# A layer of recurrent mixing, gated convolution and top-two expert feed-forward

A Trainium2 kernel in raw Bass, and a series of changes to it. Each change is traced through the code, then its result is given.

The kernel carries 264 tokens, 256 of a sequence and 8 single-step samples, through recurrent mixing, a dense feed-forward, a convolution module and a mixture of eight experts. Each engine runs its own program, and named semaphores order every hand-over; the sync queue streams weights from DRAM into slots of one SBUF arena. For the experts, the tensor engine computes logits for three token tiles listed in `TOK`, and the vector engine picks two experts per token in `msk`. Matmuls over `msk` give each token its rank within its expert and the count `cnt`. Each job then gathers up to 96 tokens through the one-hot `sel`, runs the expert in eleven slices, and scatters the result back through the gated `selg`.

## The inputs

The reference program's inputs, by name, type and shape:

~~~text
x_prompt: float32 [1, 256, 1024]
x_sample: float32 [8, 1, 1024]
state_wkv: float32 [1, 8, 16, 64, 64]
state_shift: float32 [1, 8, 1024]
state_conv: float32 [1, 8, 30, 1024]
c_prompt: float32 [1, 1024]
c_sample: float32 [8, 1024]
ada_w: float32 [2, 1024, 6144]
ada_b: float32 [2, 6144]
norm_mix_g: float32 [2, 1024]
norm_ffn_g: float32 [2, 1024]
rw_mu: float32 [1, 6, 1024]
rw_wr: float32 [1, 1024, 1024]
rw_wk: float32 [1, 1024, 1024]
rw_wv: float32 [1, 1024, 1024]
rw_wo: float32 [1, 1024, 1024]
rw_w0: float32 [1, 1024]
rw_w1: float32 [1, 1024, 64]
rw_w2: float32 [1, 64, 1024]
rw_a0: float32 [1, 1024]
rw_a1: float32 [1, 1024, 64]
rw_a2: float32 [1, 64, 1024]
rw_g1: float32 [1, 1024, 128]
rw_g2: float32 [1, 128, 1024]
rw_kk: float32 [1, 1024]
rw_ka: float32 [1, 1024]
rw_rk: float32 [1, 16, 64]
rw_lnx_g: float32 [1, 1024]
rw_lnx_b: float32 [1, 1024]
cv_pw1_w: float32 [1, 1024, 2048]
cv_pw1_b: float32 [1, 2048]
cv_dw_w: float32 [1, 31, 1024]
cv_dw_b: float32 [1, 1024]
cv_ln_g: float32 [1, 1024]
cv_ln_b: float32 [1, 1024]
cv_pw2_w: float32 [1, 1024, 1024]
cv_pw2_b: float32 [1, 1024]
ffn_w1: float32 [1, 1024, 2816]
ffn_w3: float32 [1, 1024, 2816]
ffn_w2: float32 [1, 2816, 1024]
moe_router_w: float32 [1, 1024, 8]
moe_router_b: float32 [1, 8]
moe_w1: float32 [1, 8, 1024, 1408]
moe_w3: float32 [1, 8, 1024, 1408]
moe_w2: float32 [1, 8, 1408, 1024]
final_g: float32 [1024]
final_ada_w: float32 [1024, 2048]
final_ada_b: float32 [2048]
~~~

## The kernel

This version passes the check below. Parts that the changes do not touch are left out, as marked.

~~~python
from contextlib import ExitStack
import concourse.bass as bass
from concourse import mybir
F32 = mybir.dt.float32
I32 = mybir.dt.int32
ALU = mybir.AluOpType
ACT = mybir.ActivationFunctionType
AX = mybir.AxisListType.X
D = 1024
NB = D // 128
SEQ = 256
NS = 8
T = SEQ + NS
NC = 1 + NS
C = 64
NCH = SEQ // C
CW = 31
TAPS = 18
NG = 1
NV = 6
NF = 22
NE = 8
FE = 11
CAP = 96
NJ = NE + (2 * T) // CAP
BIG = 4096.0
RMS_EPS, LN_EPS, GN_EPS = 1e-6, 1e-5, 64e-5
DECAY = -0.6065306597126334
PCOL, _n = {}, 0
for _name, _w in (("ada_b", 112), ("norm_mix_g", 16), ("norm_ffn_g", 16), ("mu", 48), ("w0", 8), ("a0", 8),
                  ("kk", 8), ("ka", 8), ("rk", 8), ("lnx_g", 8), ("lnx_b", 8), ("pw1_b", 16), ("dw_b", 8),
                  ("ln_g", 8), ("ln_b", 8), ("pw2_b", 8), ("final_g", 8), ("dw", NB * CW)):
    PCOL[_name] = _n
    _n += _w
NPAR = _n
SLOT = 2048
MSLOT = 3 * D
# ... lines 38 to 51 left out
def build(nc, io):
    ctx = ExitStack()
    with ctx:
        arena = ctx.enter_context(nc.sbuf_tensor("arena", [128, 53100], F32))
        top = [0]
        def at(off, *shape):
            n = 1
            for s in shape:
                n *= s
            v = arena[:, off:off + n]
            if len(shape) == 2:
                v = v.rearrange("p (a b) -> p a b", a=shape[0])
            if len(shape) == 3:
                v = v.rearrange("p (a b c) -> p a b c", a=shape[0], b=shape[1])
            return v
        def keep(*shape):
            n = 1
            for s in shape:
                n *= s
            v = at(top[0], *shape)
            top[0] += n
            return v
# ... lines 74 to 77 left out
        ident = keep(128)
        ones = keep(128)
        bdones = keep(128)
        m_su = keep(128)
# ... lines 82 to 90 left out
        gain = keep(NB, NC)
        smt = keep(2, NB, NS)
        eps = keep(4)
        csil = keep(NB, NC)
# ... lines 95 to 97 left out
        tri = keep(128)
        iota_c = keep(CAP)
        iota_e = keep(NE)
        eidx = keep(16)
        shb = keep(NB, NC)
        shf = keep(NB, NS)
        rwt = keep(NB, NE)
        rbr = keep(NE)
# ... lines 106 to 124 left out
        sp0 = ck + 1024 * 19
        smp = at(sp0, 6 * NB, NS)
        sst = [at(sp0 + 384 + 512 * n, NS, C) for n in range(2)]
        sq1, sq2, sq3 = (at(sp0 + 384 + 1024 + 512 * n, NS, C) for n in range(3))
        ecl = at(sp0 + 384 + 2560, NB, NCH)
        assert sp0 + 384 + 2560 + 32 <= 53100
# ... lines 131 to 143 left out
        zz = at(cvb + NB * (SEQ + CW - 1), NB, T)
        cbuf = at(cvb + NB * (SEQ + CW - 1) + 2112, NB * NS, CW)
        cprd = at(cvb + NB * (SEQ + CW - 1) + 2112 + NB * NS * CW, NB * NS, CW)
        gtap = at(cvb + NB * (SEQ + CW - 1) + 2112 + 2 * NB * NS * CW, 2, SEQ)
        glf = at(cvb, 2, T)
        gl = at(r2e, 2, T)
        NDG = (NF * T - 2 * T) // 128
        diag = at(r2e + 2 * T, NDG, 128)
        ring3 = [at(base + MSLOT * n, MSLOT) for n in range(FE)]
        mo = base + FE * MSLOT
        htm = at(mo, 3, D)
        he = at(mo + 3072, FE, CAP)
        sel = at(mo + 3072 + 1056, 3, CAP)
        selg = at(mo + 3072 + 1056 + 288, 3, CAP)
        selt = at(mo + 3072 + 1056 + 576, T)
        yout = at(mo + 3072 + 1056 + 576 + 264, D)
        mt0 = mo + 3072 + 1056 + 576 + 264 + 1024
        lg = at(mt0, 3, NE)
        sc1 = at(mt0 + 24, 3, NE)
        sc2 = at(mt0 + 48, 3, NE)
        oh1 = at(mt0 + 72, 3, NE)
        oh2 = at(mt0 + 96, 3, NE)
        msk = at(mt0 + 120, 3, NE)
        jr = at(mt0 + 144, 3, NJ + 1)
        jg = at(mt0 + 144 + 42, 3, NJ + 1)
# ... lines 169 to 177 left out
        mx = at(mt0 + 564, 6)
        silm = at(mt0 + 644, 2, CAP)
        assert mt0 + 644 + 192 <= 53100, mt0 + 964
        jobi = ctx.enter_context(nc.sbuf_tensor("jobi", [1, 8], I32))
        bank = [ctx.enter_context(nc.psum_tensor(f"bank{n}", [128, 512], F32)) for n in range(8)]
        SEMS = """consts masks c_in csil par_in x_in lora_in shift_in conv_in router_in ada_mm ada_row ada_tr ada_ev
# ... lines 184 to 187 left out
            tap_g tapped_g diag conv_mm conv_ev ln_mean ln_centered ln_square ln_root ln_scaled z_ready logits
            tokmajor tok_ev ranks_in ranked sel selg gath xe_ev w13 sil hev job y_ev sel_t selt_ev scat
            scat_ev curr curg x_job diff ediff joblist y_out shift_o wkv_o conv_o shb_ready table dve_chain
            pool_chain""".split()
        sems = {name: ctx.enter_context(nc.semaphore(name)) for name in SEMS}
        S = sems.__getitem__
        slot_in = [ctx.enter_context(nc.semaphore(f"slot_in{n}")) for n in range(12)]
        mslot_in = [ctx.enter_context(nc.semaphore(f"mslot_in{n}")) for n in range(FE)]
        cfull = [ctx.enter_context(nc.semaphore(f"chunk_bank_full{n}")) for n in range(4)]
        pfull = [ctx.enter_context(nc.semaphore(f"out_bank_full{n}")) for n in range(2)]
        pfree = [ctx.enter_context(nc.semaphore(f"out_bank_free{n}")) for n in range(2)]
        def wait(eng, name, val):
            if not (isinstance(val, int) and val <= 0):
                eng.wait_ge(sems[name], val)
# ... lines 202 to 210 left out
        def pc(name, b, n=1):
            o = PCOL[name] + b
            return par[:, o:o + n]
        HEAD = """M MT X- q NT q P2 P2T q SA- q QBT U2 q P4 P4T q Y- q S- q QKT q U3
            q P8 sample_a q Btm U4 q Ktm q Vtm q T4 q W q sample_b U5 sample_a q T5 q W2 q U6 sample_b q""".split()
        STEPS, quarter, n_sa, n_sb = [], 4 * 6, 0, 0
        def ada_quarter():
            nonlocal quarter
            STEPS.append(("ada" if quarter % 4 == 3 else "quarter", quarter // 4, quarter % 4))
            quarter += 1
# ... lines 221 to 240 left out
        GORD = [st_[1:] for st_ in STEPS if st_[0] == "prod"]
        GK = {key: k for k, key in enumerate(GORD)}
        LAST = {"M": "P", "MT": "M64", "S": "S0"}
        def gbank(c, nm):
            k = GK[c, nm]
            return bank[2 + k % 4], k % 4, k // 4 + 1
        def gfree(c, nm):
            k = GK[c, nm] - 4
            if k < 0:
                return None
            c, nm = GORD[k]
            return "e_" + LAST.get(nm, nm), c + 1 + (nm == "S")
        PORD = []
        for nm, k in (("lw1", 1), ("la1", 1), ("lg1", 1), ("w", NB), ("a", NB), ("k", NB), ("r", 4), ("kks", NB), ("r", NB),
                      ("v", 4), ("bon", NB), ("v", NB), ("smp", 3 * NB), ("g2", NB), ("gnm", NB), ("gnb", NB), ("wo", NB),
                      ("up", NF), ("down", NB), ("pw1", NB), ("pw2", NB)):
            PORD += [(nm, n) for n in range(k) if (nm, n) not in PORD]
        PK = {key: k for k, key in enumerate(PORD)}
        def pbank(key):
            k = PK[key]
            return bank[k % 2], k % 2, k // 2 + 1
        def pwait_full(eng, key):
            eng.wait_ge(pfull[pbank(key)[1]], pbank(key)[2])
        def pwait_taken(eng, key):
            eng.wait_ge(pfree[pbank(key)[1]], pbank(key)[2])
        def consumed(eng, key):
            kind, n = key
            if kind == "ada":
                eng.wait_ge(S("ada_mm"), n + 1)
            elif kind == "rkv":
                pwait_full(eng, ("krv"[n // 4], 2 * (n % 4) + 1))
            elif kind in ("wo", "pw2"):
                pwait_full(eng, (kind, 2 * n + 1))
            elif kind == "g2":
                pwait_full(eng, ("g2", NB - 1))
            elif kind == "up":
                eng.wait_ge(S("ff_up"), n + 1)
            elif kind == "pw1":
                eng.wait_ge(S("glu_mm"), n + 1)
            elif kind == "down":
                pwait_full(eng, ("down", n // 2))
        DIAGS = sorted({CW * m for m in range(NB - NV)} | {q for q in range(NDG, CW * (NB - NV), NDG)})
        TAPS_V = []
        for n in range(NG, NV, 2):
            TAPS_V += [(n + q, w) for w in range(CW) for q in range(min(2, NV - n))]
        TAP_AT = {t: k for k, t in enumerate(TAPS_V)}
        SCAT = (6, 2, 3, 7)
        TOK = [(t * (T // 3), (t + 1) * (T // 3)) for t in range(3)]
        block = ctx.enter_context(nc.Block())
        @block.sync
        def _(sp):
            sp.dma_start(csil[:, :, :], io["c"]).then_inc(S("c_in"), 16)
            for n, (key, w, s) in enumerate(plan):
                if before[n]:
                    consumed(sp, before[n])
                if n == n_first:
                    sp.wait_ge(cfull[gbank(NCH - 1, "S")[1]], gbank(NCH - 1, "S")[2])
                dst, _, _ = piece_of[key]
                src = io[key[0]] if key[0] == "g2" else io[key[0]][key[1]]
                sp.dma_start(dst, src).then_inc(slot_in[s], 16)
                if n == 1:
                    sp.dma_start(par, io["par"]).then_inc(S("par_in"), 16)
                if n == 3:
                    sp.dma_start(x[:, :, :], io["x"]).then_inc(S("x_in"), 16)
                if n == 7:
                    sp.dma_start(shf[:, :, :], io["shift"]).then_inc(S("shift_in"), 16)
                    sp.dma_start(lo1[:, :, :], io["lo1"]).then_inc(S("lora_in"), 16)
                    sp.dma_start(lo2, io["lo2"]).then_inc(S("lora_in"), 16)
                if key == ("up", 8):
                    pwait_taken(sp, ("wo", NB - 1))
                    sp.dma_start(cbuf[:, :, 0:CW - 1], io["conv"]).then_inc(S("conv_in"), 16)
                    sp.dma_start(rwt[:, :, :], io["rw"]).then_inc(S("router_in"), 16)
                    sp.dma_start(rbr[0:1, :], io["rb"]).then_inc(S("router_in"), 16)
            last = {s: key for key, w, s in plan}
            for f in range(FE):
                for s in range(12):
                    if s * SLOT < (f + 1) * MSLOT and f * MSLOT < (s + 1) * SLOT:
                        consumed(sp, last[s])
                if (f + 1) * MSLOT > 12 * SLOT:
                    pwait_full(sp, ("pw2", NB - 1))
                    sp.wait_ge(S("conv_o"), 32)
                sp.dma_start(ring3[f], io["moe"][f]).then_inc(mslot_in[f], 16)
            def stream(expert, j):
                for f in range(FE):
                    sp.wait_ge(S("job"), (j - 1) * FE + f + 1)
                    sp.dma_start(ring3[f], io["moe"][bass.ds(expert * FE + f, 1), :, :]
                                 .rearrange("a p n -> (a p) n")).then_inc(mslot_in[f], 16)
            with sp.Fori(1, NE) as j:
                stream(j, j)
            sp.wait_ge(S("joblist"), 1)
            extra = sp.value_load(jobi[0:1, 0:1], min_val=0, max_val=NJ - NE)
            with sp.If(extra > 0):
                with sp.Fori(0, extra) as m:
                    expert = sp.value_load(jobi[0:1, bass.ds(m + 1, 1)], min_val=0, max_val=NE - 1)
                    stream(expert, m + NE)
            for n in range(NB):
                sp.wait_ge(S("hadd"), 4 * NB + n + 1)
                sp.wait_ge(S("hsamp"), 5)
                sp.dma_start(io["y"][:, n, :], scr[:, n, :]).then_inc(S("y_out"), 16)
            sp.wait_ge(S("y_out"), 16 * NB)
            sp.wait_ge(S("shift_o"), 16)
            sp.wait_ge(S("wkv_o"), 16)
            sp.wait_ge(S("s_out"), 16 * NB)
            sp.wait_ge(S("conv_o"), 32)
        @block.tensor
        def _(pe):
            def arrived(key):
                dst, s, v = piece_of[key]
                pe.wait_ge(slot_in[s], v)
                return dst
            def pstart(key):
                b, i, u = pbank(key)
                if u > 1:
                    pe.wait_ge(pfree[i], u - 1)
                return b
            def pdone(key, ins):
                ins.then_inc(pfull[pbank(key)[1]], 1)
# ... lines 358 to 378 left out
            def channel_sum(src, ready, blocks=range(NB), b=bank[7]):
                for z, k in enumerate(blocks):
                    ready(k)
                    ins = pe.matmul(b[:, 128:128 + T], ones, src[:, k, :], start=(z == 0), stop=(z == NB - 1))
                ins.then_inc(S("norm_sum"), 1)
            def squares(i):
                return lambda k: pe.wait_ge(S("square"), NB * (i - 1) + k + 1)
            def modulated(i):
                def ready(k):
                    pe.wait_ge(S("hadd"), NB * (i - 1) + k + 1)
                    if k == 0:
                        pe.wait_ge(S("hsamp"), i)
                return ready
            def dense(nm, keyf, rhs, blocks=range(NB), ready=None):
                for n in blocks:
                    b = pstart((nm, n))
                    w = arrived(keyf(n // 2)).rearrange("p (o k c) -> p o k c", o=2, k=NB)
                    for k in range(NB):
                        if ready and n == 0:
                            ready(k)
                        ins = pe.matmul(b[:, 0:T], w[:, n % 2, k, :], rhs(k), start=(k == 0), stop=(k == NB - 1))
                    pdone((nm, n), ins)
            def heads_sum(nm, src):
                for n in range(NB):
                    b = pstart((nm, n))
                    pdone((nm, n), pe.matmul(b[:, 0:T], bdones, src[:, n, :], start=True, stop=True))
# ... lines 405 to 446 left out
            NEED = {
# ... lines 448 to 451 left out
            def tiles(c, nm):
                i = c % 2
                a, b, k, r = (v[:, :, C * c:C * c + C] for v in (btt, att, ktt, rt))
                return {
                    "M": [(a, b)], "MT": [(b, a)], "NT": [(k, a)], "QBT": [(b, r)], "QKT": [(k, r)],
                    "P2": [(pt_, p_)], "P2T": [(p_, pt_)], "U2": [(pp_, uu[i])], "P4": [(ppt, pp_)],
                    "P4T": [(pp_, ppt)], "U3": [(p4_, uu[i])], "P8": [(p4t, p4_)], "U4": [(pp_, uu[i])],
                    "W": [(m32, tt_)], "U5": [(ww_, uu[i])], "W2": [(m64, tt_)], "U6": [(ww_, uu[i])],
                    "X": [(a, s0st), (nt[i], vtm[i])], "SA": [(uu[i], xst)],
                    "Y": [(s0st, r), (sast, qbt[i]), (vtm[i], qkt[i])], "S": [(btm[i], sast), (ktm[i], vtm[i])]}[nm]
            def turned(c, nm):
                b, k, v = (v[:, :, C * c:C * c + C] for v in (att, ktt, vt))
                return {"Btm": b, "Ktm": k, "Vtm": v, "T4": uu[c % 2], "T5": uu[c % 2]}.get(nm)
# ... lines 465 to 553 left out
                    q = CW * m + w
                    if w == 0 or q in DIAGS:
                        pe.wait_ge(S("diag"), sum(d <= q for d in DIAGS))
                    ins = pe.matmul(bank[2 + m][:, 0:SEQ], diag[:, q % NDG, :], upad[:, NV + m, w:w + SEQ],
                                    start=(w == 0), stop=(w == CW - 1))
                ins.then_inc(S("conv_mm"), 1)
            pe.wait_ge(S("conv_done"), 1)
            def convolved(k):
                if k < NG:
                    pe.wait_ge(S("tap_g"), (k + 1) * CW)
                elif k < NV:
                    pe.wait_ge(S("tap"), TAP_AT[k, CW - 1] + 1)
                else:
                    pe.wait_ge(S("conv_ev"), k - NV + 1)
            channel_sum(zz, convolved, list(range(NG, NV - 2)) + list(range(NV, NB)) + list(range(NG)) + [NV - 2, NV - 1])
            channel_sum(scr, lambda k: pe.wait_ge(S("ln_square"), k + 1))
            dense("pw2", lambda m: ("pw2", m), lambda k: zz[:, k, :], ready=lambda k: pe.wait_ge(S("z_ready"), k + 1))
            channel_sum(scr, squares(4))
            pe.wait_ge(S("router_in"), 32)
            ready = modulated(4)
            pwait_taken(pe, ("pw2", NB - 1))
            pwait_taken(pe, ("pw2", NB - 2))
            for t, (a, b_) in enumerate(TOK):
                o = bank[0][0:b_ - a, 16 * t:16 * t + NE]
                for k in range(NB):
                    if t == 0:
                        ready(k)
                    pe.matmul(o, h[:, k, 1 + a:1 + b_], rwt[:, k, :], start=(k == 0), stop=False)
                ins = pe.matmul(o, ones[0:1, 0:b_ - a], rbr[0:1, :], start=False, stop=True)
            ins.then_inc(S("logits"), 1)
            for t, (a, b_) in enumerate(TOK):
                for g in range(2):
                    q = 2 * t + g
                    wait(pe, "tok_ev", q - 1)
                    for j in range(4):
                        ins = pe.transpose(bank[2 + q % 2][0:b_ - a, 128 * j:128 * j + 128],
                                           h[:, 4 * g + j, 1 + a:1 + b_], ident)
                    ins.then_inc(S("tokmajor"), 1)
            pe.wait_ge(S("ranks_in"), 1)
            for t, (a, b_) in enumerate(TOK):
                o = bank[0][0:b_ - a, 64 + 16 * t:64 + 16 * t + NE]
                for t2 in range(t):
                    pe.matmul(o, ones[0:T // 3, 0:b_ - a], msk[0:T // 3, t2, :], start=(t2 == 0), stop=False)
                pe.matmul(o, tri[0:b_ - a, 0:b_ - a], msk[0:b_ - a, t, :], start=(t == 0), stop=True)
            for t, (a, b_) in enumerate(TOK):
                ins = pe.matmul(bank[0][:, 128:128 + NE], ones[0:b_ - a, :], msk[0:b_ - a, t, :], start=(t == 0),
                                stop=(t == 2))
            ins.then_inc(S("ranked"), 1)
            pe.wait_ge(S("tok_ev"), 6)
            def gather(j):
                pe.wait_ge(S("sel"), j + 1)
                for g in range(2):
                    for q in range(4):
                        for t, (a, b_) in enumerate(TOK):
                            for c in range(0, 128, 32):
                                d = 128 * (4 * g + q) + c
                                ins = pe.matmul(bank[4 + g][c:c + 32, CAP * q:CAP * q + CAP],
                                                htm[0:b_ - a, t, d:d + 32], sel[0:b_ - a, t, :],
                                                start=(t == 0), stop=(t == 2))
                    ins.then_inc(S("gath"), 1)
            def down(j, f):
                pe.wait_ge(S("hev"), j * FE + f + 1)
                if f == 0:
                    wait(pe, "scat_ev", j * NB)
                for o in range(2):
                    ins = pe.matmul(bank[2 + o][0:CAP, :], he[:, f, :],
                                    ring3[f][:, 2 * D + 512 * o:2 * D + 512 * o + 512], start=(f == 0),
                                    stop=(f == FE - 1))
                ins.then_inc(S("job"), 1)
            def job(j):
                pe.wait_ge(S("xe_ev"), (j + 1) * 2)
                for f in range(FE):
                    pe.wait_ge(mslot_in[f], (j + 1) * 16)
                    w = ring3[f].rearrange("p (o k c) -> p o k c", o=3, k=NB)
                    if f >= 2:
                        pe.wait_ge(S("hev"), j * FE + f - 1)
                    for o in range(2):
                        for k in range(NB):
                            for c in range(0, 128, 32):
                                ins = pe.matmul(bank[f % 2][c:c + 32, CAP * o:CAP * o + CAP], w[:, o, k, c:c + 32],
                                                h[:, k, 0:CAP], start=(k == 0), stop=(k == NB - 1))
                    ins.then_inc(S("w13"), 1)
                    if f >= 1:
                        down(j, f - 1)
                down(j, FE - 1)
                gather(j + 1)
                pe.wait_ge(S("selg"), j + 1)
                wait(pe, "scat_ev", j * NB)
                for t, (a, b_) in enumerate(TOK):
                    ins = pe.transpose(bank[7][0:CAP, a:b_], selg[0:b_ - a, t, :], ident[0:b_ - a, 0:b_ - a])
                ins.then_inc(S("sel_t"), 1)
                pe.wait_ge(S("y_ev"), (j + 1) * 2)
                pe.wait_ge(S("selt_ev"), j + 1)
                for n in range(NB):
                    if n >= 4:
                        pe.wait_ge(S("scat_ev"), j * NB + n - 3)
                    pe.matmul(bank[SCAT[n % 4]][:, 0:T], yout[0:CAP, 128 * n:128 * n + 128], selt[0:CAP, :],
                              start=True, stop=True).then_inc(S("scat"), 1)
            gather(0)
            job(0)
            with pe.Fori(1, NE) as j:
                job(j)
            pe.wait_ge(S("joblist"), 1)
            extra = pe.value_load(jobi[0:1, 0:1], min_val=0, max_val=NJ - NE)
            with pe.If(extra > 0):
                with pe.Fori(NE, extra + NE) as j:
                    job(j)
            channel_sum(scr, squares(5))
        @block.scalar
        def _(act):
            A = act.activation
            def taken(key, ins):
                ins.then_inc(pfree[pbank(key)[1]], 1)
            def pcopy(key, out, func=ACT.Copy, rows=128, cols=T, **kw):
                pwait_full(act, key)
                b = pbank(key)[0]
                taken(key, A(out, b[0:rows, 0:cols], func, **kw))
            def ada(n):
                if n >= 28:
                    return
                act.wait_ge(S("ada_mm"), 2 * n + 2)
                wait(act, "ada_tr", n - 1)
                A(arow[0:NC, n % 2, :], bank[6][0:NC, :], ACT.Copy).then_inc(S("ada_row"), 1)
            def norm(i, sums, shift, dst, after=None):
                if i == 5:
                    act.wait_ge(S("x_new"), 1)
                square(after)
                root(i, sums)
                shifted(i, shift, dst)
            tables = [0]
            def table(func):
                wait(act, "table", tables[0])
                tables[0] += 1
                A(tset[:, 1:2], tset[:, 0:1], func).then_inc(S("table"), 1)
            def square(after):
                table(ACT.Sqrt)
                for k in range(NB):
                    if after:
                        pwait_taken(act, (after, k))
                    A(scr[:, k, :], x[:, k, :], ACT.Square).then_inc(S("square"), 1)
            def root(i, sums):
                act.wait_ge(S("norm_sum"), sums)
                A(rtmp, bank[5 if i == 1 else 7][:, 128:128 + T], ACT.Sqrt, bias=eps[:, 0:1], scale=1.0 / D)\
                    .then_inc(S("norm_root"), 1)
            def shifted(i, shift, dst):
                for k in range(NB):
                    act.wait_ge(S("hmul"), (i - 1) * NB + k + 1)
                    A(dst(k)[:, 0:SEQ], dst(k)[:, 0:SEQ], ACT.Identity, bias=mod[:, shift + k, 0:1])\
                        .then_inc(S("hadd"), 1)
# ... lines 703 to 747 left out
            COPY = {"P2": pp_, "P2T": ppt, "P4": p4_, "P4T": p4t, "P8": pp_, "Btm": btm, "Ktm": ktm, "Vtm": vtm,
# ... lines 749 to 806 left out
            act.wait_ge(S("conv_o"), 32)
            for t, (a, b_) in enumerate(TOK):
                for g in range(2):
                    act.wait_ge(S("tokmajor"), 2 * t + g + 1)
                    A(htm[0:b_ - a, t, 512 * g:512 * g + 512], bank[2 + g][0:b_ - a, :], ACT.Copy)\
                        .then_inc(S("tok_ev"), 1)
            table(ACT.Exp)
            act.wait_ge(S("diff"), 1)
            A(mx[:, 3:6], mx[:, 3:6], ACT.Exp).then_inc(S("ediff"), 1)
            def gathered(j):
                for g in range(2):
                    act.wait_ge(S("gath"), j * 2 + g + 1)
                    A(h[:, 4 * g:4 * g + 4, 0:CAP], bank[4 + g][:, 0:4 * CAP].rearrange("p (a b) -> p a b", a=4),
                      ACT.Copy).then_inc(S("xe_ev"), 1)
            def job(j):
                for f in range(FE):
# ... lines 823 to 825 left out
                    else:
                        wait(act, "hev", j * FE + f - 1)
                    A(silm[:, f % 2, :], bank[f % 2][:, 0:CAP], ACT.Silu).then_inc(S("sil"), 1)
                act.wait_ge(S("job"), (j + 1) * FE)
                wait(act, "scat", j * NB)
                for o in range(2):
                    A(yout[0:CAP, 512 * o:512 * o + 512], bank[2 + o][0:CAP, :], ACT.Copy).then_inc(S("y_ev"), 1)
                gathered(j + 1)
                act.wait_ge(S("sel_t"), j + 1)
                A(selt[0:CAP, :], bank[7][0:CAP, 0:T], ACT.Copy).then_inc(S("selt_ev"), 1)
            gathered(0)
            job(0)
# ... lines 838 to 846 left out
        def _(dve):
            chain = [0]
            def link(ins):
                chain[0] += 1
                ins.then_inc(S("dve_chain"), 1)
                dve.wait_ge(S("dve_chain"), chain[0])
            TT, TS, STT = dve.tensor_tensor, dve.tensor_scalar, dve.scalar_tensor_tensor
            def bc(v, n):
                return v.unsqueeze(2).to_broadcast([v.shape[0], v.shape[1], n])
            def mid(v, n):
                return v.unsqueeze(1).to_broadcast([v.shape[0], n, v.shape[1]])
            def ada(n):
                if n:
                    m = n - 1
                    dve.wait_ge(S("ada_tr"), m + 1)
                    o = (m % 2) * 4 * NC
                    TT(mod[:, 4 * m:4 * m + 4, :], bank[7][:, o:o + 4 * NC].rearrange("p (a b) -> p a b", a=4),
                       bc(adab[:, 4 * m:4 * m + 4], NC), ALU.add).then_inc(S("ada_ev"), 1)
# ... lines 865 to 891 left out
            def taken(key):
                return lambda ins: ins.then_inc(pfree[pbank(key)[1]], 1)
# ... lines 894 to 912 left out
            def mixture(q, m, after):
                if after:
                    pwait_full(dve, after)
                for k in range(NB):
                    ins = STT(xi[q % 2][:, k, :], xx[:, k, :], pc("mu", m * NB + k), h[:, k, 1:T + 1],
                              ALU.mult, ALU.add)
                ins.then_inc(S("xi"), 1)
# ... lines 920 to 949 left out
            link(TT(tmp[:, :, :], rt[:, :, :], ktt[:, :, :], ALU.mult))
            TT(tmp[:, :, :], tmp[:, :, :], bc(pc("rk", 0, NB), T), ALU.mult).then_inc(S("rk_prod"), 1)
            dve.wait_ge(S("expc"), 3)
            for k, v in enumerate((rt, ex, ktt, None, btt, att)):
# ... lines 954 to 968 left out
            MASK = {"M": [(p_, m_p, "P")], "MT": [(pt_, m_pt, "PT"), (m32, m_32t, "M32"), (m64, m_64t, "M64")],
                    "NT": [(nt, m_su, "NT")], "QBT": [(qbt, m_iu, "QBT")], "QKT": [(qkt, m_iu, "QKT")]}
            for step in STEPS:
                if step[0] == "ada":
                    ada(step[1])
                elif step[0] == "sample_b":
                    hp = step[1]
                    key = ("smp", 3 * hp + 2)
                    pwait_full(dve, key)
                    v = TT(sq3[:, :, :], pbank(key)[0].rearrange("p (a b) -> p a b", a=NS), mid(id64, NS), ALU.mult)
                    taken(key)(v)
                    pwait_taken(dve, key)
# ... lines 981 to 1029 left out
            def x_done():
                dve.tensor_copy(eps[:, 3:4], x[:, NB - 1, T - 1:T]).then_inc(S("x_new"), 1)
# ... lines 1032 to 1057 left out
                    else:
                        dve.wait_ge(S("tap"), TAP_AT[n, w - 1] + 1)
                        ins = STT(zz[:, n, 0:SEQ], upad[:, n, w:w + SEQ], dwp[:, n, w:w + 1], zz[:, n, 0:SEQ],
                                  ALU.mult, ALU.add)
                    ins.then_inc(S("tap"), 1)
                done[0] = upto
            for n in range(NB):
                dve.wait_ge(S("glu_gate"), n + 1)
                pwait_full(dve, ("pw1", n))
                b = pbank(("pw1", n))[0]
                STT(upad[:, n, CW - 1:CW - 1 + SEQ], b[:, 0:SEQ], pc("pw1_b", n), gl[:, n % 2, 0:SEQ], ALU.add, ALU.mult)
                taken(("pw1", n))(STT(cbuf[:, n * NS:(n + 1) * NS, CW - 1], b[:, SEQ:T], pc("pw1_b", n),
                                      gl[:, n % 2, SEQ:T], ALU.add, ALU.mult))
                there = [k for k, (m, w) in enumerate(taps) if m > n] + [len(taps)]
                convolve(max(done[0], min(there[0], TAPS * (n - NG + 1))))
            pwait_taken(dve, ("pw1", NB - 1))
            link(TT(cprd.rearrange("p (n b) w -> p n b w", n=NB), cbuf.rearrange("p (n b) w -> p n b w", n=NB),
                    dwp.unsqueeze(2).to_broadcast([128, NB, NS, CW]), ALU.mult))
            link(dve.tensor_reduce(smt[:, 0, :, :].rearrange("p a b -> p (a b)"), cprd[:, :, :], AX, ALU.add))
            TT(zz[:, :, SEQ:T], smt[:, 0, :, :], bc(pc("dw_b", 0, NB), NS), ALU.add).then_inc(S("conv_done"), 1)
            convolve(len(taps))
            dve.wait_ge(S("ln_mean"), 1)
            dve.wait_ge(S("conv_done"), 1)
            dve.wait_ge(S("tap"), len(taps))
            dve.wait_ge(S("conv_ev"), NB - NV)
            dve.wait_ge(S("tap_g"), NG * CW)
            for n in range(NB):
                TT(zz[:, n, :], zz[:, n, :], rtmp, ALU.subtract).then_inc(S("ln_centered"), 1)
            dve.wait_ge(S("ln_root"), 1)
            dve.wait_ge(S("ln_centered"), NB)
            link(dve.reciprocal(rstd, rtmp))
            for n in range(NB):
                TT(zz[:, n, :], zz[:, n, :], rstd, ALU.mult).then_inc(S("ln_scaled"), 1)
            for n in range(NB):
                pwait_full(dve, ("pw2", n))
                residual(pbank(("pw2", n))[0], n, 64, taken(("pw2", n)), bias=pc("pw2_b", n))
            pwait_taken(dve, ("pw2", NB - 1))
            pwait_taken(dve, ("pw2", NB - 2))
            norm(4, 72, 80, pc("norm_ffn_g", NB, NB), lambda k: h[:, k, 1:T + 1], h[:, :, SEQ + 1:T + 1])
            link(dve.memset(lg[:, :, :], 0.0))
            dve.wait_ge(S("logits"), 1)
            b0 = bank[0][:, 0:48].rearrange("p (t e) -> p t e", t=3)
            link(dve.tensor_copy(lg[0:T // 3, :, :], b0[0:T // 3, :, 0:NE]))
            def best(src, m, oh):
                link(dve.tensor_reduce(m, src[:, :, :], AX, ALU.max))
                link(TT(sc1[:, :, :], src[:, :, :], bc(m, NE), ALU.is_equal))
                link(TT(sc1[:, :, :], sc1[:, :, :], mid(iota_e, 3), ALU.mult))
                link(dve.tensor_reduce(cur[:, 0:3], sc1[:, :, :], AX, ALU.max))
                link(TT(oh[:, :, :], sc1[:, :, :], bc(cur[:, 0:3], NE), ALU.is_equal))
            best(lg, mx[:, 0:3], oh1)
            link(STT(sc2[:, :, :], oh1[:, :, :], -3e38, lg[:, :, :], ALU.mult, ALU.add))
            best(sc2, mx[:, 3:6], oh2)
            TT(msk[:, :, :], oh1[:, :, :], oh2[:, :, :], ALU.add).then_inc(S("ranks_in"), 1)
            TT(mx[:, 3:6], mx[:, 3:6], mx[:, 0:3], ALU.subtract).then_inc(S("diff"), 1)
            dve.memset(jg[:, :, :], 0.0)
            dve.memset(jr[:, :, :], -BIG)
            link(dve.memset(sc2[:, :, :], 0.0))
            dve.wait_ge(S("ranked"), 1)
            rk = bank[0][:, 64:112].rearrange("p (t e) -> p t e", t=3)
            dve.tensor_copy(cnt, bank[0][:, 128:128 + NE])
            link(dve.tensor_copy(sc2[0:T // 3, :, :], rk[0:T // 3, :, 0:NE]))
            link(STT(sc1[:, :, :], sc2[:, :, :], BIG, msk[:, :, :], ALU.add, ALU.mult))
            link(TS(jr[:, :, 0:NE], sc1[:, :, :], -BIG, None, ALU.add))
            def pick(j):
                dve.tensor_copy(cur[:, 0:3].unsqueeze(2), jr[:, :, bass.ds(j, 1)]).then_inc(S("curr"), 1)
                dve.wait_ge(S("curr"), j + 1)
                for t in range(3):
                    ins = TS(sel[:, t, :], iota_c, cur[:, t:t + 1], None, ALU.is_equal)
                ins.then_inc(S("sel"), 1)
            pick(0)
            dve.wait_ge(S("ediff"), 1)
            link(TS(mx[:, 0:3], mx[:, 3:6], 1.0, None, ALU.add))
            link(dve.reciprocal(mx[:, 0:3], mx[:, 0:3]))
            link(TT(mx[:, 3:6], mx[:, 0:3], mx[:, 3:6], ALU.mult))
            link(TT(oh1[:, :, :], oh1[:, :, :], bc(mx[:, 0:3], NE), ALU.mult))
            link(TT(oh2[:, :, :], oh2[:, :, :], bc(mx[:, 3:6], NE), ALU.mult))
            link(TT(jg[:, :, 0:NE], oh1[:, :, :], oh2[:, :, :], ALU.add))
            for k in range(2):
                TS(rx[:, :, NE * k:NE * k + NE], sc1[:, :, :], -float(CAP * (k + 1)), None, ALU.add)
                dve.tensor_copy(gx[:, :, NE * k:NE * k + NE], jg[:, :, 0:NE])
                ins = TS(flg[:, NE * k:NE * k + NE], cnt, float(CAP * (k + 1)), None, ALU.is_gt)
            link(ins)
            link(dve.tensor_tensor_scan(pos, ones[:, 0:16], flg, 0.0, ALU.mult, ALU.add))
            for m in range(NJ - NE):
                link(STT(jm, pos, float(m + 1), flg, ALU.is_equal, ALU.mult))
                link(TT(jt[:, :, :], rx[:, :, :], mid(jm, 3), ALU.mult))
                link(dve.tensor_reduce(cur[:, 3:6], jt[:, :, :], AX, ALU.add))
                TS(jr[:, :, NE + m], cur[:, 3:6], -BIG, None, ALU.add)
                link(TT(jt[:, :, :], gx[:, :, :], mid(jm, 3), ALU.mult))
                dve.tensor_reduce(jg[:, :, NE + m], jt[:, :, :], AX, ALU.add)
                link(TT(jm, jm, eidx, ALU.mult))
                link(dve.tensor_reduce(jobf[:, m + 1:m + 2], jm, AX, ALU.add))
            link(dve.tensor_copy(jobf[:, 0:1], pos[:, 15:16]))
            dve.tensor_copy(jobi[0:1, 0:NJ - NE + 1], jobf[0:1, 0:NJ - NE + 1]).then_inc(S("joblist"), 1)
            dve.wait_ge(S("joblist"), 1)
            def job(j):
                dve.tensor_copy(cur[:, 3:6].unsqueeze(2), jg[:, :, bass.ds(j, 1)]).then_inc(S("curg"), 1)
                dve.wait_ge(S("curg"), j + 1)
                wait(dve, "sel_t", j)
                for t in range(3):
                    ins = TS(selg[:, t, :], iota_c, cur[:, t:t + 1], cur[:, 3 + t:4 + t], ALU.is_equal, ALU.mult)
                ins.then_inc(S("selg"), 1)
                dve.wait_ge(S("gath"), 2 * j + 2)
                dve.wait_ge(S("selg"), j + 1)
                pick(j + 1)
                for f in range(FE):
                    dve.wait_ge(S("sil"), j * FE + f + 1)
                    TT(he[:, f, :], bank[f % 2][:, CAP:2 * CAP], silm[:, f % 2, :], ALU.mult).then_inc(S("hev"), 1)
                for n in range(NB):
                    dve.wait_ge(S("scat"), j * NB + n + 1)
# ... lines 1168 to 1183 left out
        def _(pool):
            chain = [0]
            def link(ins):
                chain[0] += 1
                ins.then_inc(S("pool_chain"), 1)
                pool.wait_ge(S("pool_chain"), chain[0])
            AS = pool.affine_select
            def where(out, src, base_, step, cm, op=ALU.is_ge, fill=0.0):
                pat = [[step, out.shape[1]]] if isinstance(step, int) else step
                link(AS(out=out, in_=src, compare_op=op, fill=fill, base=base_, pattern=pat, channel_multiplier=cm))
            pool.memset(ones, 1.0)
            pool.memset(tset, 1.0)
            link(pool.memset(ident, 0.0))
# ... lines 1197 to 1205 left out
            link(pool.memset(scanm[:, SEQ:T], 0.0))
            where(tri, ones, -1, 1, -1)
            for q in range(2):
                p = slice(64 * q, 64 * q + 64)
                where(m_iu[p, :], m_iu[p, :], 0, 1, -1)
                link(pool.tensor_copy(id64[p, :], ident[p, 64 * q:64 * q + 64]))
            for m, w in ((m_pt, 16), (m_32t, 32)):
                v = m.rearrange("p (a b) -> p a b", b=w)
                o = ones.rearrange("p (a b) -> p a b", b=w)
                link(AS(out=v, in_=o, compare_op=ALU.is_ge, fill=0.0, base=0, pattern=[[-w, 128 // w], [0, w]],
                        channel_multiplier=1))
# ... lines 1217 to 1226 left out
            link(ins)
            pool.iota(iota_c, pattern=[[1, CAP]], base=0, channel_multiplier=0, allow_small_or_imprecise_dtypes=True)
            pool.iota(iota_e, pattern=[[-1, NE]], base=NE, channel_multiplier=0, allow_small_or_imprecise_dtypes=True)
            pool.iota(eidx, pattern=[[0, 2], [1, NE]], base=0, channel_multiplier=0,
# ... lines 1231 to 1234 left out
            def vec(k, hp):
                return smp[:, k * NB + hp, :].unsqueeze(2).to_broadcast([128, NS, C])
            def load(hp):
                if hp >= 2:
                    pool.wait_ge(S("s_out"), 16 * (hp - 1))
                pool.dma_start(sst[hp % 2][:, :, :], io["state"][hp]).then_inc(S("s_in"), 16)
            def terms(hp):
                s = sst[hp % 2]
                pool.wait_ge(S("s_in"), 16 * (hp + 1))
                if hp:
                    pwait_full(pool, ("smp", 3 * hp - 1))
                TTp(sq1[:, :, :], s[:, :, :], vec(4, hp), ALU.mult).then_inc(S("s_terms"), 1)
                TTp(sq2[:, :, :], id64.unsqueeze(1).to_broadcast([128, NS, C]), vec(3, hp), ALU.mult)\
                    .then_inc(S("s_terms"), 1)
            load(0)
            terms(0)
            link(pool.memset(hrep[0:16, :, :], 1.0))
            for out, src, cm, step in ((hsum, ones.rearrange("p (a b) -> p a b", a=NB), 1, [[128, NB], [-C, 16]]),
                                       (hrep[0:16, :, :], hrep[0:16, :, :], -C, [[128, NB], [1, 128]])):
                link(AS(out=out, in_=src, compare_op=ALU.is_ge, fill=0.0, base=0, pattern=step, channel_multiplier=cm))
# ... lines 1255 to 1307 left out
def _blocks(w):
    k, n = w.shape
    return w.reshape(k // 128, 128, n // 128, 128).transpose(2, 1, 0, 3)
def _rows(v):
    return v.reshape(-1, 128).T
def _cols(w):
    n = w.shape[1] // 512
    return w.reshape(2, 4, 128, n, 512).transpose(3, 0, 2, 1, 4).reshape(2 * n, 128, 4 * 512)
def _layout(np, a):
# ... lines 1317 to 1344 left out
    arr["shift"] = feat(f["state_shift"][0])
    arr["conv"] = f["state_conv"][0].reshape(NS, CW - 1, NB, 128).transpose(3, 2, 0, 1).reshape(128, NB * NS, CW - 1)
    arr["state"] = f["state_wkv"][0].reshape(NS, NB, 2, C, C).transpose(1, 2, 4, 0, 3).reshape(NB, 128, NS, C)
    return {k: np.ascontiguousarray(v) for k, v in arr.items()}
_OUTS = {"y": (128, NB, T), "shift_out": (128, NB, NC), "wkv_out": (128, NB, C), "state_out": (NB, 128, NS, C),
         "convp": (128, NB, CW - 1), "convs": (128, NB * NS, CW - 1)}
def kernel(**inputs):
    import numpy as np
    import concourse.bacc as bacc
    from concourse.bass_utils import run_bass_kernel_spmd
    arrays = _layout(np, inputs)
    nc = bacc.Bacc("TRN2", target_bir_lowering=False, num_devices=1)
    io = {k: nc.dram_tensor("in_" + k, a.shape, mybir.dt.from_np(a.dtype), kind="ExternalInput").ap()
          for k, a in arrays.items()}
    io.update({k: nc.dram_tensor("out_" + k, s, F32, kind="ExternalOutput").ap() for k, s in _OUTS.items()})
# ... lines 1360 to 1364 left out
    wkv = r["wkv_out"].reshape(2, C, NB, C).transpose(2, 0, 3, 1).reshape(1, 1, 2 * NB, C, C)
    wkv_s = r["state_out"].reshape(NB, 2, C, NS, C).transpose(3, 0, 1, 4, 2).reshape(1, NS, 2 * NB, C, C)
    cp = r["convp"].transpose(2, 1, 0).reshape(1, 1, CW - 1, D)
    cs = r["convs"].reshape(128, NB, NS, CW - 1).transpose(2, 3, 1, 0).reshape(1, NS, CW - 1, D)
    out = (y[None, :SEQ], y[SEQ:, None], wkv, sh[None, :1], cp, wkv_s, sh[None, 1:], cs)
    return tuple(np.ascontiguousarray(v) for v in out)
~~~

## The check

Each version is built for the chip and then run in the instruction-level simulator with its race detector on. The run must end, and the outputs must be finite and agree with the reference within bounds. A version can fail by a data race (a PSUM bank conflict among them), a semaphore race, a deadlock, NaN or inf, wrong values, a read of memory that it has not written, or a refusal by the build. The simulator fills memory that was never written with NaN and refuses most reads of bytes that still belong to an earlier tile.

## Change 1, to the kernel above

~~~diff
--- before.py
+++ after.py
@@ -285,7 +285,7 @@
             TAPS_V += [(n + q, w) for w in range(CW) for q in range(min(2, NV - n))]
         TAP_AT = {t: k for k, t in enumerate(TAPS_V)}
         SCAT = (6, 2, 3, 7)
-        TOK = [(t * (T // 3), (t + 1) * (T // 3)) for t in range(3)]
+        TOK = [(0, 128), (128, 256), (256, T)]
         block = ctx.enter_context(nc.Block())
         @block.sync
         def _(sp):
@@ -593,7 +593,7 @@
             for t, (a, b_) in enumerate(TOK):
                 o = bank[0][0:b_ - a, 64 + 16 * t:64 + 16 * t + NE]
                 for t2 in range(t):
-                    pe.matmul(o, ones[0:T // 3, 0:b_ - a], msk[0:T // 3, t2, :], start=(t2 == 0), stop=False)
+                    pe.matmul(o, ones[:, 0:b_ - a], msk[:, t2, :], start=(t2 == 0), stop=False)
                 pe.matmul(o, tri[0:b_ - a, 0:b_ - a], msk[0:b_ - a, t, :], start=(t == 0), stop=True)
             for t, (a, b_) in enumerate(TOK):
                 ins = pe.matmul(bank[0][:, 128:128 + NE], ones[0:b_ - a, :], msk[0:b_ - a, t, :], start=(t == 0),
@@ -629,9 +629,8 @@
                         pe.wait_ge(S("hev"), j * FE + f - 1)
                     for o in range(2):
                         for k in range(NB):
-                            for c in range(0, 128, 32):
-                                ins = pe.matmul(bank[f % 2][c:c + 32, CAP * o:CAP * o + CAP], w[:, o, k, c:c + 32],
-                                                h[:, k, 0:CAP], start=(k == 0), stop=(k == NB - 1))
+                            ins = pe.matmul(bank[f % 2][:, CAP * o:CAP * o + CAP], w[:, o, k, :], h[:, k, 0:CAP],
+                                            start=(k == 0), stop=(k == NB - 1))
                     ins.then_inc(S("w13"), 1)
                     if f >= 1:
                         down(j, f - 1)
@@ -1097,7 +1096,8 @@
             link(dve.memset(lg[:, :, :], 0.0))
             dve.wait_ge(S("logits"), 1)
             b0 = bank[0][:, 0:48].rearrange("p (t e) -> p t e", t=3)
-            link(dve.tensor_copy(lg[0:T // 3, :, :], b0[0:T // 3, :, 0:NE]))
+            dve.tensor_copy(lg[:, 0:2, :], b0[:, 0:2, 0:NE])
+            link(dve.tensor_copy(lg[0:NS, 2:3, :], b0[0:NS, 2:3, 0:NE]))
             def best(src, m, oh):
                 link(dve.tensor_reduce(m, src[:, :, :], AX, ALU.max))
                 link(TT(sc1[:, :, :], src[:, :, :], bc(m, NE), ALU.is_equal))
@@ -1114,8 +1114,9 @@
             link(dve.memset(sc2[:, :, :], 0.0))
             dve.wait_ge(S("ranked"), 1)
             rk = bank[0][:, 64:112].rearrange("p (t e) -> p t e", t=3)
+            dve.tensor_copy(sc2[:, 0:2, :], rk[:, 0:2, 0:NE])
             dve.tensor_copy(cnt, bank[0][:, 128:128 + NE])
-            link(dve.tensor_copy(sc2[0:T // 3, :, :], rk[0:T // 3, :, 0:NE]))
+            link(dve.tensor_copy(sc2[0:NS, 2:3, :], rk[0:NS, 2:3, 0:NE]))
             link(STT(sc1[:, :, :], sc2[:, :, :], BIG, msk[:, :, :], ALU.add, ALU.mult))
             link(TS(jr[:, :, 0:NE], sc1[:, :, :], -BIG, None, ALU.add))
             def pick(j):
~~~

The change makes the token tiles 128, 128 and 8 long, adapts the rank matmuls and the `lg` and `sc2` copies, and issues each `w13` matmul over 128 output partitions at once. Two things are to be checked: whether every consumer of `TOK` reads exactly the rows its tile holds, and whether both accumulation groups in `bank[f % 2]` keep their sums under the wider `start` flags.

Tiles 0 and 1 fill 128 partitions and tile 2 fills 8. Logits, transposes, `htm`, `cnt`, `sel` and `selg` all slice with `b_ - a`. The copies into `lg` and `sc2` take 128 partitions for `0:2` and `NS`, which is 8, for `2:3`. The rank matmuls read `msk[:, t2, :]` only for `t2` 0 or 1, where every partition is a token. Partitions 8 to 127 of tile 2 do pick experts 0 and 1 from their zero logits, but the matmuls read that tile only as `msk[0:b_ - a, t, :]`. A linked copy follows each unlinked one, and the page "VectorE: DVE Perf Modes" of the Trainium skill lists a semaphore and one intervening op among the remedies for a stale same-engine read.

In `bank[f % 2]` group `o` 0 takes columns 0 to 95 and finishes all eight `k` before group 1 starts on columns 96 to 191. By the skill's page "PSUM — Partial Sum Buffer", a starting matmul clears the bank's written bits, not its data. The second start meets a finished sum and leaves it readable.

Verdict: it passes the check.

Result: the version passed the check.

## Change 2, on top of change 1

~~~diff
--- before.py
+++ after.py
@@ -605,11 +605,9 @@
                 for g in range(2):
                     for q in range(4):
                         for t, (a, b_) in enumerate(TOK):
-                            for c in range(0, 128, 32):
-                                d = 128 * (4 * g + q) + c
-                                ins = pe.matmul(bank[4 + g][c:c + 32, CAP * q:CAP * q + CAP],
-                                                htm[0:b_ - a, t, d:d + 32], sel[0:b_ - a, t, :],
-                                                start=(t == 0), stop=(t == 2))
+                            ins = pe.matmul(bank[4 + g][:, CAP * q:CAP * q + CAP],
+                                            htm[0:b_ - a, t, 128 * (4 * g + q):128 * (4 * g + q) + 128],
+                                            sel[0:b_ - a, t, :], start=(t == 0), stop=(t == 2))
                     ins.then_inc(S("gath"), 1)
             def down(j, f):
                 pe.wait_ge(S("hev"), j * FE + f + 1)
~~~

The change replaces the four 32-column matmuls in `gather` by one matmul over 128 columns of `htm`. Two things are to be checked: whether each `start=(t == 0)` matmul leaves the finished column groups of `bank[4 + g]` intact, and whether the slice of `htm` puts the same features on the same partitions that `gathered` copies into `h`.

For each `q` the three tiles run back to back into columns `CAP * q` to `CAP * q + CAP` of `bank[4 + g]`: `t` 0 starts, `t` 1 and 2 add. The next `q` starts only after that, on the next 96 columns, and four groups take 384 of the bank's 512. As the Trainium skill's page "PSUM — Partial Sum Buffer" states, a start clears written bits over the bank in all quadrants it writes, while the data stays. A cleared bit matters only to a group that still has to add, and the earlier groups have ended. Finished columns stay intact.

The split form sent columns `d` to `d + 32`, with `d = 128 * (4 * g + q) + c`, to partitions `c` to `c + 32`. The merged slice begins at `128 * (4 * g + q)` and is 128 wide, so column `128 * (4 * g + q) + p` lands on partition `p`, for the same token rows `0:b_ - a`. `gathered` views the 384 columns as four blocks and writes `h[:, 4 * g:4 * g + 4, 0:CAP]`, the feature block `4 * g + q` that `w13` multiplies by `w[:, o, k, :]`.

Verdict: it passes the check.

Result: the version passed the check.

## Change 3, on top of change 2

~~~diff
--- before.py
+++ after.py
@@ -593,7 +593,7 @@
             for t, (a, b_) in enumerate(TOK):
                 o = bank[0][0:b_ - a, 64 + 16 * t:64 + 16 * t + NE]
                 for t2 in range(t):
-                    pe.matmul(o, ones[:, 0:b_ - a], msk[:, t2, :], start=(t2 == 0), stop=False)
+                    pe.matmul(o, ones[0:T // 3, 0:b_ - a], msk[0:T // 3, t2, :], start=(t2 == 0), stop=False)
                 pe.matmul(o, tri[0:b_ - a, 0:b_ - a], msk[0:b_ - a, t, :], start=(t == 0), stop=True)
             for t, (a, b_) in enumerate(TOK):
                 ins = pe.matmul(bank[0][:, 128:128 + NE], ones[0:b_ - a, :], msk[0:b_ - a, t, :], start=(t == 0),
~~~

The change limits the contraction of the earlier-tile rank matmuls to the first `T // 3` partitions of `ones` and `msk`. Two things are to be checked: whether those partitions of `msk[:, t2, :]` include every token of the earlier tiles in `TOK`, and whether the ranks in `sc2` stay distinct within each expert, so that `sel` gives each slot one token.

`TOK` puts tokens 0 to 127 and 128 to 255 on 128 partitions each, and `T // 3` is 88. The contraction over `msk[0:T // 3, t2, :]` therefore leaves out tokens 88 to 127 of tile 0 and 216 to 255 of tile 1. Each left-out token has two entries in `msk`, 80 entries per tile over eight experts. The own-tile matmul with `tri` still counts all 128 rows.

Take one expert with `u` choices in the first 88 rows of tile 0 and `v` in rows 88 to 127. Tile 0 gives out ranks 0 to `u + v - 1`. Tile 1 begins at `u` instead of `u + v`, so its first tokens repeat the ranks of tokens 88 to 127. Tile 2 likewise begins at the rank already given to the expert's first token among 216 to 255. Equal ranks make `iota_c` match the same slot in `sel`. `gather` adds the features of both tokens, and both receive the expert's output for that sum. Sequence tokens and the eight samples in tile 2 are both hit.

Verdict: it gives wrong values.

Result: the version gave wrong values.

~~~text
output 0 (1, 256, 1024): relative error 4.004e-01 (under 2e-2 is asked for); farthest at (0, 216, 993): -7.8244709968566895 for 0.36554399132728577
output 1 (8, 1, 1024): relative error 7.018e-01 (under 2e-2 is asked for); farthest at (4, 0, 341): 6.902302265167236 for 0.6722016334533691
output 2 (1, 1, 16, 64, 64): relative error 7.055e-06 (under 2e-2 is asked for); farthest at (0, 0, 11, 8, 19): 15.906654357910156 for 15.906846046447754
output 3 (1, 1, 1024): relative error 3.378e-06 (under 2e-2 is asked for); farthest at (0, 0, 349): -4.082342624664307 for -4.082356929779053
output 4 (1, 1, 30, 1024): relative error 5.349e-06 (under 2e-2 is asked for); farthest at (0, 0, 17, 910): -2.5247538089752197 for -2.524780035018921
[cut]
~~~

## Change 4, to the kernel above

~~~diff
--- before.py
+++ after.py
@@ -593,7 +593,7 @@
             for t, (a, b_) in enumerate(TOK):
                 o = bank[0][0:b_ - a, 64 + 16 * t:64 + 16 * t + NE]
                 for t2 in range(t):
-                    pe.matmul(o, ones[0:T // 3, 0:b_ - a], msk[0:T // 3, t2, :], start=(t2 == 0), stop=False)
+                    pe.matmul(o, ones[:, 0:b_ - a], msk[:, t2, :], start=(t2 == 0), stop=False)
                 pe.matmul(o, tri[0:b_ - a, 0:b_ - a], msk[0:b_ - a, t, :], start=(t == 0), stop=True)
             for t, (a, b_) in enumerate(TOK):
                 ins = pe.matmul(bank[0][:, 128:128 + NE], ones[0:b_ - a, :], msk[0:b_ - a, t, :], start=(t == 0),
~~~

The change extends the contraction of the earlier-tile rank matmuls from the first `T // 3` partitions of `ones` and `msk` to all 128. Two things are to be checked: whether the ranks in `sc2` stay within the slots of the jobs that `cnt` provides, and whether `msk` is zero on the partitions of each earlier tile that hold no token.

`cnt` comes from `msk[0:b_ - a, t, :]`, 88 rows per tile, so it counts real tokens. An expert with `n` tokens gets one job of `CAP`, 96 slots, and further jobs only where `flg` finds `cnt` above 96 or 192. A rank must stay below 96 when `n` is at most 96.

`lg` is set to zero, and the copy fills partitions 0 to 87. On partitions 88 to 127 `best` sees eight equal logits; `iota_e` falls from 8 to 1, so `oh1` picks expert 0 and `oh2` expert 1. `msk` is 1 there for both. The full contraction adds these 40 rows once for tile 1 and twice for tile 2, raising the ranks on experts 0 and 1 by 40 and 80. The 528 choices average 66 per expert. A true rank of 65 in tile 2 becomes 145, and in tile 1 a true rank of 56 becomes 96. Neither matches any value of `iota_c` in the single job, so `sel` and `selg` have no entry and the token loses that expert's contribution.

Verdict: it gives wrong values.

Result: the version gave wrong values.

~~~text
output 0 (1, 256, 1024): relative error 1.596e-01 (under 2e-2 is asked for); farthest at (0, 171, 993): -0.8567765355110168 for -7.537231922149658
output 1 (8, 1, 1024): relative error 3.490e-01 (under 2e-2 is asked for); farthest at (6, 0, 733): -0.6868603229522705 for -7.931808948516846
output 2 (1, 1, 16, 64, 64): relative error 7.049e-06 (under 2e-2 is asked for); farthest at (0, 0, 11, 8, 19): 15.906654357910156 for 15.906851768493652
output 3 (1, 1, 1024): relative error 3.378e-06 (under 2e-2 is asked for); farthest at (0, 0, 349): -4.082342624664307 for -4.082356929779053
output 4 (1, 1, 30, 1024): relative error 5.292e-06 (under 2e-2 is asked for); farthest at (0, 0, 17, 910): -2.5247538089752197 for -2.524778366088867
[cut]
~~~
